# A change to a kernel

A Trainium2 kernel in Tile. Each change is traced through the code before it is run; then its result is given, and at the end why.

## The inputs

From the reference program:

~~~python
D_MODEL = 1024
BATCH = 1
SEQ = 512
DEPTH = 2
GRID_W = 64
CTX_LEN = 256
A_HEADS = 4
A_HD = 64
A_WIDTH = A_HEADS * 2 * A_HD
B_HEADS = 8
B_HD = 64
B_WIDTH = B_HEADS * B_HD
B_DECAY_RANK = 64
B_ICL_RANK = 64
B_GATE_RANK = 128
C_WIDTH = 512
N_BRANCH = 3
IN_SIZES = (A_WIDTH, A_WIDTH, A_WIDTH,
            B_WIDTH, B_WIDTH, B_WIDTH,
            B_DECAY_RANK, B_ICL_RANK, B_GATE_RANK,
            C_WIDTH, C_WIDTH, C_WIDTH,
            N_BRANCH * D_MODEL)
N_IN = 3 * A_WIDTH + 3 * B_WIDTH + B_DECAY_RANK + B_ICL_RANK + B_GATE_RANK + 3 * C_WIDTH + N_BRANCH * D_MODEL
N_EXPERTS = 16
EXPERT_FF = 1024
CAPACITY_FACTOR = 2
ROPE_THETA = 10000.0
Q_BLOCK = 128
NORM_EPS = 1e-6
GN_EPS = 64e-5
kernel_name = "hybrid_diffusion_trunk"
~~~

The reference program's inputs, by name, type and shape:

~~~text
x: float32 [1, 512, 1024]
c: float32 [1, 1024]
ctx: float32 [1, 256, 1024]
c_ctx: float32 [1024]
norm1_g: float32 [2, 1024]
norm2_g: float32 [2, 1024]
ada_w: float32 [2, 1024, 6144]
ada_b: float32 [2, 6144]
w_in: float32 [2, 1024, 7936]
q_norm_g: float32 [2, 64]
k_norm_g: float32 [2, 64]
diff_lambda: float32 [2, 4, 64]
diff_subln_g: float32 [2, 128]
rwkv_conv_w: float32 [2, 3, 1536]
rwkv_w0: float32 [2, 2, 512]
rwkv_w_up: float32 [2, 2, 64, 512]
rwkv_a0: float32 [2, 2, 512]
rwkv_a_up: float32 [2, 2, 64, 512]
rwkv_g_up: float32 [2, 128, 512]
rwkv_k_k: float32 [2, 512]
rwkv_k_a: float32 [2, 512]
rwkv_r_k: float32 [2, 8, 64]
rwkv_ln_g: float32 [2, 512]
rwkv_ln_b: float32 [2, 512]
conv_w: float32 [2, 3, 512]
w_branch: float32 [2, 3, 512, 1024]
w_out: float32 [2, 1024, 1024]
router_w: float32 [2, 1024, 16]
exp_w1: float32 [2, 16, 1024, 1024]
exp_w3: float32 [2, 16, 1024, 1024]
exp_w2: float32 [2, 16, 1024, 1024]
~~~

## The kernel

This version passes the check below. Parts that the changes do not touch are left out, as marked.

~~~python
import math
from collections import deque
from contextlib import ExitStack, nullcontext
import concourse.bass as bass
import concourse.tile as tile
from concourse import mybir
from concourse.masks import make_identity
F32 = mybir.dt.float32
F32R = mybir.dt.float32r
F16 = mybir.dt.float16
BF16 = mybir.dt.bfloat16
I32 = mybir.dt.int32
AF = mybir.ActivationFunctionType
ALU = mybir.AluOpType
AX = mybir.AxisListType
PSUM = bass.MemoryType.PSUM
DRAM = bass.MemoryType.DRAM
P = 128
D = 1024
KT = 8
SEQ = 512
# ... lines 22 to 25 left out
NE = 16
CL = SEQ // 8
CC = CTX // 8
HD = 64
# ... lines 30 to 46 left out
def seg_chunks(n):
    s = int(n >= 4)
    a, b = chunks(n)
    return s, a - 4 * s, b - 4 * s, 4 + 4 * s
# ... lines 51 to 53 left out
class Trunk:
# ... lines 55 to 62 left out
    def pe(self, op, *a, **k):
        if not self.ordered:
            return op(*a, **k)
        with self.tc.issue_after(self.last) if self.last is not None else nullcontext():
# ... lines 67 to 73 left out
    def mm_group(self, out_lhsT_rhs):
        first = None
        for o, a, b in out_lhsT_rhs:
            if first is None:
# ... lines 78 to 95 left out
    def load_w(self, src, row0, nk, col0, ncol, pool=None):
# ... lines 97 to 104 left out
        self.lo_eng.tensor_tensor(lo, raw, hi.bitcast(F32), ALU.subtract)
        return hi, lo
    def unit(self, col, full, use, end=None, hp=None):
        tc, hp = self.tc, self.fill_hp if hp is None else hp
        with tc.high_priority(hp):
            hi, lo = self.load_w(self.i["w_in"][self.l], 0, KT, col, P)
        yield 0.0
        pairs = ((hi, self.hhi), (hi, self.hlo), (lo, self.hhi))
        for a, n in ((CTX, SEQ), (0, CTX))[:2 if full else 1]:
            ps = self.psmm.tile([P, 512], F32, name="pw", tag="fl", bufs=self.mm_bufs["fl"])
            for k in range(KT):
                for j, (w, h) in enumerate(pairs):
                    self.mm(ps[:, :n], w[:, k], h[:, k, a:a + n], k == 0 and j == 0, k == KT - 1 and j == 2)
                    if k == KT - 1 and j == 2:
                        with tc.high_priority(hp):
                            use(a, n, ps[:, :n])
                    yield n / 2400
        if end:
            with tc.high_priority(hp):
                end()
    def piece(self, l, g, k, t):
# ... lines 126 to 135 left out
        yield 0.0
# ... lines 137 to 144 left out
        yield 0.9
    def put(self, gen, n_raw=1, n_w=1, at=None):
        u = {"gen": gen, "raw": n_raw, "w": n_w, "loaded": False, "done": False}
        if at is None:
# ... lines 149 to 152 left out
    def need(self, u):
        while not u["done"]:
# ... lines 155 to 166 left out
    def spend(self, t):
        self.due += t
        while self.due > 0 and self.units:
# ... lines 170 to 174 left out
            if c is None:
# ... lines 176 to 195 left out
    def masks(self, mk):
# ... lines 197 to 220 left out
        for l in range(6):
            blk(a, l + 1)
            blk(b, l)
            v.tensor_tensor(a, a, b, ALU.subtract)
# ... lines 225 to 262 left out
    def scale(self, l, n, m, r):
        a = self.L[l]
        g = a["cols"][:, r:r + KT][:, None].to_broadcast([P, 2, KT])
# ... lines 266 to 307 left out
    def ada_load(self, l, g, pool, tag, bufs=1):
# ... lines 309 to 319 left out
    def row_bcast(self, dst, rows, c, w, ps, tag):
        for j in range(2):
            pb = ps.tile([P, 512], F32, name="pb", tag=tag)
            r = 32 * (c + j) + w
            self.mm(pb, self.ident[:, r:r + 1].to_broadcast([P, P]), rows, True, True)
            self.nc.scalar.activation(dst[:, j * 512:(j + 1) * 512], pb, AF.Copy)
    def norm_rows(self, npool, xs, s):
# ... lines 327 to 333 left out
        rstd = self.rsqrt(npool, ss, [P, nb], f"nr{s}")
        for b in range(nb):
            xn = self.xn[b0 + b] = npool.tile([P, D], F32, name=f"xn{b0 + b}")
            v.tensor_scalar(xn, xs[b0 + b], rstd[:, b:b + 1], None, ALU.mult)
    def norm_T(self, npool, ps, xs, seg):
        nc, v = self.nc, self.nc.vector
        b0, nb = SEGB[seg]
        s, n = 1 - seg, nb * P
        for k in range(KT):
            pt = ps.tile([P, 4, P], F32, name="nt", tag="nt")
            for b in range(nb):
                self.tr(pt[:, b], xs[b0 + b][:, k * P:(k + 1) * P])
            src = pt[:, :nb].rearrange("p b t -> p (b t)")
            sc, sh = self.s1[:, s, k:k + 1], self.sh1[:, s, k:k + 1]
            hi = self.hhi[:, k, b0 * P:b0 * P + n]
            lo = self.hlo[:, k, b0 * P:b0 * P + n]
            h = npool.tile([P, 512], F32, name="nh", tag="nh", bufs=3)[:, :n]
            nc.scalar.activation(h, src, AF.Identity, bias=sh, scale=sc)
            if False:
                nc.scalar.activation(hi, h, AF.Copy)
            else:
                v.tensor_copy(hi, h)
            (nc.gpsimd if k % 2 == 1 else v).tensor_tensor(lo, h, hi.bitcast(F32), ALU.subtract)
    def x_src(self, l, b):
        if l:
            return self.xd[b * P:(b + 1) * P, :]
        if b < 2:
            return self.i["ctx"][0, b * P:(b + 1) * P, :]
        return self.i["x"][0, (b - 2) * P:(b - 1) * P, :]
    def conv_evac(self, dst, j, a, n, ps):
        nc = self.nc
        w = [self.cols[:, R_CONV + 12 * t + j:R_CONV + 12 * t + j + 1] for t in range(3)]
        nc.scalar.activation(dst[:, a:a + n], ps, AF.Copy, scale=w[1])
        nc.vector.scalar_tensor_tensor(
            dst[:, a + 1:a + n], ps[:, 0:n - 1], w[0], dst[:, a + 1:a + n], ALU.mult, ALU.add
        )
        nc.vector.scalar_tensor_tensor(
            dst[:, a:a + n - 1], ps[:, 1:n], w[2], dst[:, a:a + n - 1], ALU.mult, ALU.add
        )
    @staticmethod
    def two(v, a, b):
        if b > a:
            return v[:, a:b + 1:b - a]
        return v[:, a:(b - 1 if b else None):b - a]
    def mm_n(self, ps, lhsT, rhs, full):
        self.mm(ps[0], lhsT, rhs[:, CTX:], True, True)
        if full:
            self.mm(ps[1][:, :CTX], lhsT, rhs[:, :CTX], True, True)
    def banks(self, full=True):
        bank = lambda n: self.psmm.tile([P, 512], F32, name=n, tag="mm", bufs=self.mm_bufs["mm"])
        a, b = bank("ba"), bank("bb") if full else None
        return a, b
    def bank(self):
        return self.psmm.tile([P, 512], F32, name="bk", tag="mm", bufs=self.mm_bufs["mm"])
    def lora(self, full):
        nc, rp = self.nc, self.rp
        self.wal = rp.tile([P, N], F32, name="wal", tag="wal", bufs=1)
        self.sgl = rp.tile([P, N], F32, name="sgl", tag="sgl", bufs=1)
        self.ups = rp.tile([P, 2, P], F32, name="ups")
        def decay(a, n, ps):
            nc.scalar.activation(self.wal[0:64, a:a + n], ps[0:64], AF.Tanh)
            nc.vector.tensor_copy(self.wal[64:128, a:a + n], ps[64:128])
        def gate(a, n, ps):
            g = self.sgl[:, a:a + n]
            nc.scalar.activation(g, ps, AF.Tanh, scale=0.5)
            nc.vector.tensor_scalar(g, g, 0.5, 0.5, ALU.mult, ALU.add)
        return self.unit(C_WL, True, decay), self.unit(C_GL, full, gate)
    def pair(self, p, full):
        nc, rp = self.nc, self.rp
        v = nc.vector
        q = type("Pair", (), {})()
        q.p, q.win, q.gup, q.u = p, {}, None, {}
        q.kk, q.vt, q.D, q.a, q.bv, q.y = ([None, None] for _ in range(6))
        def load():
            for d in range(2):
                cs = slice(p * P, (p + 1) * P)
                nc.sync.dma_start(self.ups[0:64, d], self.i["rwkv_w_up"][self.l, d, :, cs])
                nc.sync.dma_start(self.ups[64:128, d], self.i["rwkv_a_up"][self.l, d, :, cs])
        def proj(name, col, j, whole):
            def use(a, n, ps):
                if getattr(q, name, None) is None:
                    setattr(q, name, rp.tile([P, N], F32, name="p" + name, tag="p" + name, bufs=2))
                self.conv_evac(getattr(q, name), j, a, n, ps)
            return self.unit(col + p * P, whole, use, hp=self.prep_hp)
        q.key = lambda: proj("k", C_RK, 4 + p, True)
        q.value = lambda: proj("v", C_RV, 8 + p, True)
# ... lines 420 to 425 stand in the diff
            sq = rp.tile([P, SEQ], F32, name="sq", tag="t512", bufs=2)
            kkc = self.cols[:, R_KK + p:R_KK + p + 1]
            nc.scalar.activation(sq[:, :n], q.k[:, a:a + n], AF.Square, scale=kkc)
            yield
            pss = self.psmm.tile([P, nb, 2], F32, name="pss", tag="mm", bufs=self.mm_bufs["mm"])
            for b in range(nb):
                self.mm(pss[:, b], sq[:, b * P:(b + 1) * P], self.bones[:, 0:128:64], True, True)
            ss = rp.tile([P, 4, 2], F32, name="kss", tag="kss")[:, :nb]
            v.tensor_scalar(ss, pss, 1e-24, None, ALU.max)
            rn = self.rsqrt(rp, ss, [P, nb, 2], f"kr{s}")
# ... lines 436 to 441 stand in the diff
            v.scalar_tensor_tensor(kk, q.k[:, a:a + n], kkc, ps[:, :n], ALU.mult, ALU.mult)
# ... lines 443 to 448 stand in the diff
            yield
        def rates(s):
            b0, nb = SEGB[s]
            a, n, nch = b0 * P, nb * P, 2 * nb
            D = q.D[s] = rp.tile([P, 2, nch, 65], F32, name="D", tag=f"D{s}")
            ta = q.a[s] = rp.tile([P, 2, n], F32, name="a", tag=f"a{s}")
            if s == 0:
                q.f = rp.tile([P, 2, NCH], F32, name="f", tag="f", bufs=2)
                q.lm = rp.tile([P, 2, NCH], F32, name="lm", tag="lm")
            nc.gpsimd.memset(D[:, 0, :, 0:1], 0.0)
            nc.gpsimd.memset(D[:, 1, :, 64:65], 0.0)
            for d in range(2):
                w0, a0 = self.w0h[:, 4 * d + p:4 * d + p + 1], self.a0h[:, 4 * d + p:4 * d + p + 1]
                ps = self.bank()
                self.mm(ps[:, :n], self.ups[0:64, d], self.wal[0:64, a:a + n], True, True)
                sig = D[:, d, :, 1 - d:65 - d]
                nc.scalar.activation(
                    sig, ps[:, :n].rearrange("p (c i) -> p c i", i=64), AF.Tanh, bias=w0, scale=0.5
                )
                v.tensor_scalar(sig, sig, 0.5, 0.5, ALU.mult, ALU.add)
                flat = D[:, d].rearrange("p c x -> p (c x)")
                m = self.scan0[:, :nch].rearrange("p c x -> p (c x)")
                if d:
                    flat = flat[:, ::-1]
                v.tensor_tensor_scan(flat, m, flat, 0.0, ALU.mult, ALU.add)
                yield
                ps = self.bank()
                self.mm(ps[:, :n], self.ups[64:128, d], self.wal[64:128, a:a + n], True, True)
                nc.scalar.activation(ta[:, d], ps[:, :n], AF.Tanh, bias=a0, scale=0.5)
                v.tensor_scalar(ta[:, d], ta[:, d], 0.5, 0.5, ALU.mult, ALU.add)
                yield
            n0 = 2 * b0
            f, lm = q.f[:, :, n0:n0 + nch], q.lm[:, :, n0:n0 + nch]
            for d in range(2):
                o = slice(None, None, 1 - 2 * d)
                nc.gpsimd.tensor_copy(lm[:, d], D[:, d, o, 32])
                v.tensor_tensor(
                    D[:, d, o], D[:, d, o], lm[:, d, :, None].to_broadcast([P, nch, 65]), ALU.subtract
                )
                nc.gpsimd.tensor_copy(f[:, d], D[:, d, o, 64 - 64 * d])
            x = slice(max(n0 - 1, 0), n0 + nch - 1)
            nc.gpsimd.tensor_tensor(q.f[:, :, x], q.f[:, :, x], q.lm[:, :, x.start + 1:x.stop + 1], ALU.add)
            nc.scalar.activation(q.f[:, :, x], q.f[:, :, x], AF.Exp, scale=S_DEC)
        def bonus(s):
            b0, nb = SEGB[s]
            a, n = b0 * P, nb * P
            if full or s:
                self.need(q.u["receptance"])
                if q.gup is None:
                    q.gup = rp.tile([P, P], F32, name="gup", tag="gup")
                    nc.sync.dma_start(q.gup, self.i["rwkv_g_up"][self.l, :, p * P:(p + 1) * P])
                t = q.bv[s] = rp.tile([P, n], F32, name="bv", tag=f"bv{s}")
                nc.gpsimd.tensor_tensor(t, q.a[s][:, 0], q.a[s][:, 1], ALU.add)
                nc.scalar.activation(
                    t, t, AF.Identity, bias=self.c02[:, p:p + 1], scale=self.c1[:, p:p + 1]
                )
                v.tensor_tensor(t, t, q.k[:, a:a + n], ALU.mult)
                rkc = self.cols[:, R_RK + p:R_RK + p + 1]
                v.scalar_tensor_tensor(t, q.r[:, a:a + n], rkc, t, ALU.mult, ALU.mult)
                yield
                ps = self.bank()
                self.mm(ps[:, :n], self.bones, t, True, True)
                v.tensor_tensor(t, ps[:, :n], q.v[:, a:a + n], ALU.mult)
                yield
        q.load = load
        q.removal, q.rows, q.rates, q.bonus = removal, rows, rates, bonus
        return q
    def requarter(self, src, nb, dst):
        nc = self.nc
        pt = self.psmm.tile([P, 4, P], F32, name="rq", tag="mm", bufs=self.mm_bufs["mm"])
        for b in range(nb):
            self.tr(pt[:, b], src[:, b * P:(b + 1) * P])
        for c in range(2):
            for h in range(2):
                s = pt[64 * c:64 * c + 64, :nb, 64 * h:64 * h + 64]
                if h:
                    nc.scalar.activation(dst(c, h), s, AF.Copy)
                else:
                    nc.vector.tensor_copy(dst(c, h), s)
    def window(self, q, n, emit, kb):
        nc, rp, p = self.nc, self.rp, q.p
# ... lines 530 to 533 left out
        s, z0, z1, nch = seg_chunks(n)
        dd = self.two(q.D[s].rearrange("p d c x -> p (d c) x"), z0, nch + z1)
        th = self.two(q.a[s].rearrange("p d (c i) -> p (d c) i", i=64), z0, nch + z1)
# ... lines 537 to 539 left out
        ev = lambda t: t[:, 0:132].rearrange("p (d x) -> p d x", x=66)[:, :, 0:65]
        nc.scalar.activation(ev(e), dd, AF.Exp, scale=S_DEC)
        nc.scalar.activation(ev(e3), dd, AF.Exp, scale=-S_DEC)
# ... lines 543 to 558 left out
        yield
# ... lines 560 to 562 left out
        for h in range(2):
# ... lines 564 to 567 left out
            if n:
                f = q.f[hs, :, n - 1, None, None].to_broadcast([64, 2, nm, 64])
# ... lines 570 to 572 left out
        yield
# ... lines 574 to 583 left out
        if emit:
            hi = lambda t: t.rearrange("p d m (h i) -> p (d m) h i", h=2)
            in0 = ps[:, 1].rearrange("p d m i -> p (d m) i")[:, :, None].to_broadcast([P, 4, 2, 64])
            v.tensor_tensor(hi(g.sc), in0, hi(self.scm), ALU.mult)
        else:
            hi = lambda t: t[:, :, 0].rearrange("p d (h i) -> p d h i", h=2)
            in0 = ps[:, 1, :, 0, None].to_broadcast([P, 2, 2, 64])
            v.tensor_tensor(hi(g.sc), in0, hi(self.scm), ALU.mult)
        yield
# ... lines 593 to 604 left out
        nc.gpsimd.tensor_tensor(
            nb, g.sc[:, :, 0], self.ident[:, None].to_broadcast([P, 2, P]), ALU.add
        )
        yield
        x = xt = None
        for l in range(6):
# ... lines 611 to 615 left out
            if l == 0:
# ... lines 617 to 619 left out
                yield
                continue
            yield
            ps = prod()
            for d in range(2):
                self.mm(ps[:, d], wt[:, d], xt[:, d], True, True)
            if l < 5:
                ps2 = prod(1)
                for d in range(2):
                    self.mm(ps2[:, d], xt[:, d], wt[:, d], True, True)
                x = mat("xx")
                nc.scalar.activation(x, ps2, AF.Copy)
                xt = mat("xt")
            else:
                xt = mat("xtr", F32R, "xtr", 4)
            nc.scalar.activation(xt, ps, AF.Copy)
            if l < 5:
                yield
        g.xt = xt
    def value_rows(self, q, n):
        t = self.rp.tile([P, 2, 2, HD], F32, name="V", tag="V", bufs=3)
        s, z0, z1, _ = seg_chunks(n)
        for h in range(2):
            ho = slice(64 - 64 * h, 128 - 64 * h)
            self.nc.gpsimd.tensor_copy(t[ho, :, h], self.two(q.vt[s][ho], z0, z1))
        return t
    def chain(self, q, n, V, emit):
        nc, rp, tc = self.nc, self.rp, self.tc
        v = nc.vector
        g = q.win.pop(n)
        if n == 0:
            V = self.value_rows(q, 0)
            for h, hs in enumerate(HALVES):
                nc.gpsimd.memset(V[hs, :, h], 0.0)
        last = n == NCH - 1
        out = None if last else self.value_rows(q, n + 1)
        if n and not last:
            sf = rp.tile([P, 2, HD], F32, name="sf", tag="sf")
            fc = q.f[:, :, n - 1]
            for h, hs in enumerate(HALVES):
                nc.gpsimd.tensor_tensor(
                    sf[hs], V[hs, :, h], fc[hs, :, None].to_broadcast([64, 2, HD]), ALU.mult
                )
        pz = self.psz.tile([P, 2, 2, HD], F32, name="pz", tag="z")
        zz, aa = pz[:, 0], pz[:, 1]
        for h, hs in enumerate(HALVES):
            for d in range(2):
                self.mma(zz[hs, d], g.sv[:, d, h, 0], V[:, d, h], d == 0)
        py = self.psz.tile([P, 2, 2, HD], F32, name="py", tag="y")
        pss, yy = py[:, 0], py[:, 1]
        r = rp.tile([P, 2, HD], F32R, name="zr", tag="zr", bufs=2)
        nc.scalar.activation(r, zz, AF.Copy)
        yield
        for d in range(2):
            self.mma(aa[:, d], g.xt[:, d], r[:, d])
        sa = rp.tile([P, 2, HD], F32, name="sa", tag="sa", bufs=2)
        nc.scalar.activation(sa, aa, AF.Copy)
        yield
        for d in range(2):
            self.mma(zz[:, d], g.sc[:, d, 0], sa[:, d])
        r = rp.tile([P, 2, HD], F32R, name="zr", tag="zr", bufs=2)
        v.tensor_tensor(r, zz, sa, ALU.subtract)
        if emit:
            for h, hs in enumerate(HALVES):
                for d in range(2):
                    self.mma(yy[hs, d], g.sv[:, d, h, 1], V[:, d, h], d == 0)
        yield
        for d in range(2):
            self.mma(aa[:, d], g.xt[:, d], r[:, d])
        for h, hs in enumerate(HALVES):
            v.tensor_copy(V[hs, :, h], aa[hs])
        if emit:
            sa = rp.tile([P, 2, HD], F32, name="sa", tag="sa", bufs=2)
            nc.scalar.activation(sa, aa, AF.Copy)
        yield
        if not last:
            for h, hs in enumerate(HALVES):
                for d in range(2):
                    self.mma(pss[hs, d], g.tok[:, d, h], V[:, d, h], d == 0 and not emit)
            for h, hs in enumerate(HALVES):
                if n:
# ... lines 701 to 706 stand in the diff
            s, z0, z1, nch = seg_chunks(n)
            if n % 4 == 0 and n < 8:
# ... lines 709 to 715 stand in the diff
        b0, nb = SEGB[s]
# ... lines 717 to 735 stand in the diff
        yt = rp.tile([P, SEQ], F32, name="yt", tag="t512", bufs=2)[:, :n]
        ytv = yt.rearrange("p (b c i) -> p b c i", c=2, i=64)
        self.requarter(ys.rearrange("p c x -> p (c x)"), nb, lambda c, h: ytv[64 * h:64 * h + 64, :, c])
        yield
        self.need(self.gate)
        pg = self.bank()[:, :n]
        self.mm(pg, q.gup, self.sgl[:, a:a + n], True, True)
        lng = self.cols[:, R_LNG + p:R_LNG + p + 1]
        v.scalar_tensor_tensor(yt, yt, lng, bv, ALU.mult, ALU.add)
        v.scalar_tensor_tensor(yt, yt, self.lnb2[:, p:p + 1], pg, ALU.add, ALU.mult)
        nc.sync.dma_start(self.ybd[p][:, a:a + n], yt)
    def rwkv_phase(self, full):
        nc, tc = self.nc, self.tc
        with ExitStack() as st:
            self.rp = st.enter_context(tc.tile_pool(reuse_waits="tile", name="rw", bufs=1))
            psrw = st.enter_context(tc.tile_pool(reuse_waits="tile", name="psrw", bufs=1, space=PSUM))
            self.slots = [psrw.tile([P, 512], F32, name=f"slot{j}") for j in range(3)]
            self.psmm = st.enter_context(tc.tile_pool(reuse_waits="tile", name="psmm", bufs=1, space=PSUM))
            self.psz = st.enter_context(tc.tile_pool(reuse_waits="tile", name="psz", bufs=1, space=PSUM))
            kb = [[self.rp.tile([P, 2, P], F32, name=f"{n}{a}") for n in ("kbd", "cbd")] for a in range(2)]
            for t in sum(kb, []):
                nc.gpsimd.memset(t, 0.0)
            self.mm_bufs = {"mm": 1, "fl": 2}
            self.units, self.raws, self.ws, self.due = [], [], [], 0.0
            pairs = [self.pair(p, full) for p in range(4)]
            decay, gate = self.lora(full)
            decay = self.put(decay)
            for f in ("key", "receptance", "value"):
                pairs[0].u[f] = self.put(getattr(pairs[0], f)())
            self.gate = self.put(gate)
            big, small = [], []
            for p in range(4):
                big += self.conv_branch(p, full)
            for j in range(KT):
                big += self.gates(j, full)
            todo = [(self.l, 1), (self.l, 2)] if self.l == 0 else []
            todo += [(self.l + 1, g) for g in range(3)] if full else []
            for t in todo:
                row = {}
                small += [self.piece(*t, k, row) for k in range(KT)]
            done = 0
            for n, u in enumerate(big):
                self.put(u)
                upto = (n + 1) * len(small) // len(big)
                for x in small[done:upto]:
                    self.put(x, 2, 0)
                done = upto
            gens, side = {}, deque()
# ... lines 784 to 796 stand in the diff
                at = 0.0
                for pos, _, gen, hp in sorted(ev, key=lambda e: e[:2]):
                    self.spend((pos - at) * dense)
                    at = pos
# ... lines 801 to 808 stand in the diff
            q = pairs[0]
            q.load()
# ... lines 811 to 817 stand in the diff
            for p, q in enumerate(pairs):
                nxt = pairs[p + 1] if p < 3 else None
                self.state = None
                when = {0: [q.bonus(0)], 2: [q.bonus(1)]}
                if p:
                    when[0].insert(0, self.readout(pairs[p - 1], 1))
                if full:
                    when[4] = [self.readout(q, 0)]
                if nxt:
                    for c, fs in self.PREP.items():
                        for f, a in fs:
                            when.setdefault(c, []).append(getattr(nxt, f)(a))
                    nxt.load()
                    for n, f in enumerate(("key", "receptance", "value")):
                        nxt.u[f] = self.put(getattr(nxt, f)(), at=n)
                for c in range(NCH):
                    n = p * NCH + c
                    side += when.get(c, ())
                    play(rate, self.chain(q, c, self.state, full or c >= 4), [(n + 1 + a, 5) for a in range(3)])
            side.append(self.readout(q, 1))
            play(rate, n_side=6)
            self.spend(1e9)
            self.ordered = False
    PREP = {
        3: (("rates", 0),), 6: (("removal", 0), ("rows", 0)), 8: (("rates", 1), ("removal", 1), ("rows", 1)),
    }
    hp = 9000
    prep_hp = 7500
    fill_hp = 4000
    win_hp = 4000
    def conv_branch(self, p, full):
        nc, rp = self.nc, self.rp
        v = nc.vector
        a0 = 0 if full else CTX
        cw = [self.cols[:, R_CW + 4 * t + p:R_CW + 4 * t + p + 1] for t in range(3)]
        t = {}
        def first(a, n, ps):
            if "cg" not in t:
                t["cg"] = rp.tile([P, N], F32, name="cg", tag="st0")
            nc.scalar.activation(t["cg"][:, a:a + n], ps, AF.Copy)
        def second(a, n, ps):
            cg = t["cg"]
            if "y" not in t:
                t["y"] = rp.tile([P, N], F32, name="cy", tag="st1")
            y = t["y"]
            v.tensor_tensor(cg[:, a:a + n], cg[:, a:a + n], ps, ALU.mult)
            nc.scalar.activation(y[:, a:a + n], cg[:, a:a + n], AF.Copy, scale=cw[1])
            v.scalar_tensor_tensor(
                y[:, a + 1:a + n], cg[:, a:a + n - 1], cw[0], y[:, a + 1:a + n], ALU.mult, ALU.add
            )
            v.scalar_tensor_tensor(
                y[:, a:a + n - 1], cg[:, a + 1:a + n], cw[2], y[:, a:a + n - 1], ALU.mult, ALU.add
            )
        def third(a, n, ps):
            v.tensor_tensor(t["y"][:, a:a + n], t["y"][:, a:a + n], ps, ALU.mult)
        def end():
            nc.sync.dma_start(self.ycd[p][:, a0:], t["y"][:, a0:])
        return [
            self.unit(C_CG + p * P, full, first),
            self.unit(C_XV + p * P, full, second),
            self.unit(C_BG + p * P, full, third, end),
        ]
    def gates(self, j, full):
        nc, rp = self.nc, self.rp
        a0 = 0 if full else CTX
        def one(b):
            t = {}
            def use(a, n, ps):
                if not t:
                    t["g"] = rp.tile([P, N], F32, name="gt", tag=f"st{b % 2}")
                nc.scalar.activation(t["g"][:, a:a + n], ps, AF.Tanh, scale=0.5)
            def end():
                nc.sync.dma_start(self.gd[b][j][:, a0:], t["g"][:, a0:])
            return self.unit(C_GATE + b * D + j * P, full, use, end)
        return [one(b) for b in range(3)]
    def attn_consts(self, ap):
        nc, i, l = self.nc, self.i, self.l
        v = nc.vector
        rt = ap.tile([P, 2, 4, HD], F32, name="rt")
        nc.sync.dma_start(rt, i["rope"].rearrange("t (b p) d -> p t b d", p=P))
        self.gain, self.rope = {}, {}
        for n in ("q", "k"):
            g = ap.tile([P, HD], F32, name=f"g_{n}")
            nc.sync.dma_start(g, i[f"{n}_norm_g"][l].partition_broadcast(P))
            r = ap.tile([P, 2, 4, HD], F32, name=f"r_{n}")
            v.tensor_tensor(r[:, 0], rt[:, 0], g[:, None].to_broadcast([P, 4, HD]), ALU.mult)
            for h in range(2):
                hs, ho = slice(32 * h, 32 * h + 32), slice(32 - 32 * h, 64 - 32 * h)
                v.tensor_tensor(
                    r[:, 1, :, hs], rt[:, 1, :, hs], g[:, None, ho].to_broadcast([P, 4, 32]), ALU.mult
                )
            self.gain[n], self.rope[n] = g, r
        lv = ap.tile([P, 4, HD], F32, name="lv")
        nc.sync.dma_start(lv.rearrange("p a b -> p (a b)"), i["diff_lambda"][l].rearrange("a b -> (a b)").partition_broadcast(P))
        pr = ap.tile([P, 2, HD], F32, name="lpr")
        v.tensor_tensor(pr, lv[:, 0:4:2], lv[:, 1:4:2], ALU.mult)
        e = ap.tile([P, 2], F32, name="le")
        v.tensor_reduce(e, pr, axis=AX.X, op=ALU.add)
        nc.scalar.activation(e, e, AF.Exp)
        self.nlam = ap.tile([P, 1], F32, name="nlam")
        v.tensor_tensor(self.nlam, e[:, 1:2], e[:, 0:1], ALU.subtract)
        v.tensor_scalar(self.nlam, self.nlam, -self.lam_init, None, ALU.add)
    def w_in_tm(self, col, blocks, evac):
        ws = [self.load_w(self.i["w_in"][self.l], 4 * P * j, 4, col, 256) for j in range(2)]
# ... lines 922 to 929 left out
    def qk_rows(self, n, hp, blocks):
# ... lines 931 to 933 left out
        x = ap.tile([P, NB, 4, HD], F32, name=f"x{n}", tag=f"x{n}", bufs=2)
        ss = ap.tile([P, NB, 4], F32, name="ass", tag="ass", bufs=2)
        def evac(b, pt):
            pv = pt.rearrange("p (m d) -> p m d", d=HD)
            sq = ap.tile([P, 4, HD], F32, name="asq", tag="asq", bufs=2)
            nc.scalar.activation(sq, pv, AF.Square)
            nc.scalar.activation(x[:, b], pv, AF.Copy)
            v.tensor_reduce(ss[:, b], sq, axis=AX.X, op=ALU.add)
        self.w_in_tm((C_Q if n == "q" else C_K) + 256 * hp, blocks, evac)
        s_ = ss[:, b0:]
        v.tensor_scalar(s_, s_, 1.0 / HD, NORM_EPS, ALU.mult, ALU.add)
        rn = self.rsqrt(ap, s_, [P, nb, 4], "ar")
        xb = x[:, b0:]
        v.tensor_tensor(xb, xb, rn[:, :, :, None].to_broadcast([P, nb, 4, HD]), ALU.mult)
        if b0 == 0:
            g = self.gain[n][:, None, None].to_broadcast([P, 2, 4, HD])
            v.tensor_tensor(x[:, 0:2], x[:, 0:2], g, ALU.mult)
        for b in range(2, NB):
            c, s = (self.rope[n][:, t, b - 2] for t in range(2))
            t = ap.tile([P, 4, HD], F32, name="rot", tag="rot", bufs=2)
            for h in range(2):
                hs, ho = slice(32 * h, 32 * h + 32), slice(32 - 32 * h, 64 - 32 * h)
                nc.gpsimd.tensor_tensor(
                    t[:, :, hs], x[:, b, :, ho], s[:, None, hs].to_broadcast([P, 4, 32]), ALU.mult
                )
            v.tensor_tensor(x[:, b], x[:, b], c[:, None].to_broadcast([P, 4, HD]), ALU.mult)
            v.tensor_tensor(x[:, b], x[:, b], t, ALU.add)
        return x
    def attention(self, full):
        nc, tc = self.nc, self.tc
        v = nc.vector
        with ExitStack() as st:
# ... lines 966 to 975 left out
            for hp in range(2):
                xk = self.qk_rows("k", hp, list(range(NB)))
                xq = self.qk_rows("q", hp, qb)
                xv = ap.tile([P, NB, 256], F32, name="xv", tag="xv", bufs=2)
                self.w_in_tm(C_V + 256 * hp, range(NB), lambda b, pt: nc.scalar.activation(xv[:, b], pt, AF.Copy))
                for h2 in range(2):
                    h = 2 * hp + h2
                    kT = ap.tile([P, N], F32, name="kT", tag="kT", bufs=2)
                    for b0, nb in ((0, 2), (2, 4)):
                        for src, dst in ((xk, None), (xq, qp)):
                            if dst is not None and b0 < qb[0]:
# ... lines 987 to 992 left out
                            if dst is None:
# ... lines 994 to 999 left out
                    for b in qb:
                        nk = CTX if b < 2 else N
                        ps_ = []
                        for m in range(2):
# ... lines 1004 to 1011 left out
                            v.tensor_reduce(mx, sc[:, :nk], axis=AX.X, op=ALU.max)
                            v.tensor_scalar(mx, mx, -(HD ** -0.5), None, ALU.mult)
                            pr = ap.tile([P, N], F32, name="pr", tag=f"pr{m}", bufs=2)
                            sm = ap.tile([P, 1], F32, name="sm", tag="sm", bufs=4)
                            nc.scalar.activation(
                                pr[:, :nk], sc[:, :nk], AF.Exp, bias=mx, scale=HD ** -0.5, accum_out=sm
# ... lines 1018 to 1054 left out
    def merge(self, gp, full):
# ... lines 1056 to 1059 left out
        with ExitStack() as st:
            mp = st.enter_context(tc.tile_pool(reuse_waits="tile", name="mg", bufs=1))
            self.psrt = self.rst.enter_context(
                tc.tile_pool(reuse_waits="tile", name="rtps", bufs=2, space=PSUM, side="right"))
# ... lines 1064 to 1072 left out
            with tc.tile_pool(reuse_waits="tile", name="br", bufs=2, side="right") as bp:
                for b, src in branches:
                    hl = bp.tile([P, 2, 4, nt], F32R, name="yhl", tag="hl")
                    hi, lo = hl[:, 0], hl[:, 1]
                    for p in range(4):
# ... lines 1078 to 1080 left out
                        v.tensor_tensor(lo[:, p], y, hi[:, p].bitcast(F32), ALU.subtract)
                    for jp in range(4):
                        wh, wl = self.load_w(self.i["w_branch"][l, b], 0, 4, jp * 256, 256)
                        for j2 in range(2):
# ... lines 1085 to 1100 left out
                            if b == 0:
                                hi_, lo_ = mhi[j], mlo[j] = mt(F32R, "mhi"), mt(F32R, "mlo")
                                nc.scalar.activation(hi_, m[j], AF.Copy)
                                v.tensor_tensor(lo_, m[j], hi_.bitcast(F32), ALU.subtract)
# ... lines 1105 to 1111 left out
            self.xq = self.xst.enter_context(tc.tile_pool(reuse_waits="tile", name="xq", bufs=1, side="right"))
            self.xn = {b: self.xq.tile([P, D], F32, name=f"xn{b}", tag="xn", bufs=len(order) + 1) for b in order}
            self.rt = self.rst.enter_context(tc.tile_pool(reuse_waits="tile", name="rt", bufs=1, side="right"))
            wo = st.enter_context(tc.tile_pool(reuse_waits="tile", name="wo", bufs=1, side="right"))
# ... lines 1116 to 1120 left out
            for half, blocks in ((0, lat), (1, lat), (1, ctx), (0, ctx))[:4 if full else 2]:
                if blocks is not ctx or half == 0:
# ... lines 1123 to 1128 left out
                for b in blocks:
# ... lines 1130 to 1141 left out
                    if blocks is lat and half:
# ... lines 1143 to 1148 left out
                if blocks is lat and half:
# ... lines 1150 to 1153 left out
    def routing(self, full):
# ... lines 1155 to 1158 left out
        for s in range(2 if full else 1):
            nc.vector.tensor_tensor(rws[:, s], rw, self.s2[:, s, :, None].to_broadcast([P, KT, NE]), ALU.mult)
        pt = self.psmm.tile([P, 2, NE], F32, name="psh", tag="mm", bufs=self.mm_bufs["mm"])
        self.mm_group([
            (pt[:, s], self.sh2[:, s, k:k + 1].to_broadcast([P, P]), rw[:, k])
# ... lines 1164 to 1170 left out
    def route(self, b, pool):
# ... lines 1172 to 1176 left out
        for j in range(2):
# ... lines 1178 to 1183 left out
            for q in range(4):
                w = self.rws[:, s, 4 * j + q]
                if first is None:
# ... lines 1187 to 1194 left out
    def router(self, s, mp):
# ... lines 1196 to 1200 left out
        bc = lambda t: t[:, :, None].to_broadcast([P, n, NE])
        v.tensor_reduce(mx, lg, axis=AX.X, op=ALU.max)
        v.tensor_tensor(a, lg, bc(mx), ALU.subtract)
        nc.scalar.activation(a, a, AF.Exp)
        v.tensor_reduce(sm, a, axis=AX.X, op=ALU.add)
        v.reciprocal(sm, sm)
        v.tensor_tensor(a, a, bc(sm), ALU.mult)
# ... lines 1208 to 1227 left out
    def experts(self, full):
# ... lines 1229 to 1233 left out
        with ExitStack() as st:
# ... lines 1235 to 1251 left out
            for b in self.xs:
# ... lines 1253 to 1255 left out
                (nc.gpsimd if b in (2, 3) else v).tensor_tensor(xlo[b], self.xn[b], xhi[b].bitcast(F32), ALU.subtract)
# ... lines 1257 to 1290 left out
    def gather(self, grp, full, streams, post, aff, xhi, xlo):
# ... lines 1292 to 1298 left out
        for b in range(4):
            v.tensor_tensor(
                gl[:, b], self.iota[:, None].to_broadcast([P, 4, CL]),
                post[0][:, b, es, None].to_broadcast([P, 4, CL]), ALU.is_equal,
            )
        if full:
            gc = ep.tile([P, 2, 4, CC], F32R, name="gc", tag="gc")
            g.gct = ep.tile([P, CTX], F32R, name="gtc", tag="gtc", bufs=2)
            for b in range(2):
                v.tensor_tensor(
                    gc[:, b], self.iota[:, None, :CC].to_broadcast([P, 4, CC]),
                    post[1][:, b, es, None].to_broadcast([P, 4, CC]), ALU.is_equal,
# ... lines 1311 to 1350 left out
    def load_e(self, name, ge, c):
        w = self.ew.pop((name, ge, c), None)
        if w is None:
# ... lines 1354 to 1408 left out
        py = self.psy.tile([P, 512], F32, name="py", tag="py")
# ... lines 1410 to 1443 left out
    def scatter(self, y, gcol, g2r, gt, b0, nb, by_block=False):
# ... lines 1445 to 1447 left out
        for nh in range(2):
# ... lines 1449 to 1452 left out
            (v if by_block else self.ylo_eng[nh]).tensor_tensor(lo, yn, hi.bitcast(F32), ALU.subtract)
# ... lines 1454 to 1497 left out
    def layer(self, l, full):
# ... lines 1499 to 1501 left out
        with ExitStack() as st:
            self.wp = pool(st, "w", 2)
            hp = pool(st, "hT")
            self.hhi, self.hlo = (hp.tile([P, KT, N], F32R, name=n) for n in ("hhi", "hlo"))
# ... lines 1506 to 1540 left out
        self.xp = pool(self.xst, "xp", side="right")
# ... lines 1542 to 1553 left out
def rope_tables():
    import numpy as np
    half = HD // 2
# ... lines 1557 to 1560 left out
    ang = np.concatenate([r[:, None] * inv, c[:, None] * inv], axis=-1).astype(np.float32)
# ... lines 1562 to 1578 left out
~~~

## The check

Each version is built for the chip and then run in the instruction-level simulator with its race detector on. The run must end, and the outputs must be finite and agree with the reference within bounds. A version can fail by a data race, a semaphore race, a deadlock, NaN or inf, wrong values, a read of memory that it has not written, or a refusal by the build. The simulator fills memory that was never written with NaN and refuses most reads of bytes that still belong to an earlier tile. Tile gives a tile its slot at its first write; tiles of one tag take their slots in the order in which the code first writes them, while other ready work may be reordered; a deadlock over slots is found when the kernel is built.

## Change 1, to the kernel above

~~~diff
--- before.py
+++ after.py
@@ -420,6 +420,7 @@
         q.receptance = lambda: proj("r", C_R, p, full)
         def removal(s):
             self.need(q.u["key"])
+            yield
             b0, nb = SEGB[s]
             a, n = b0 * P, nb * P
             kk = q.kk[s] = rp.tile([P, n], F32, name="kk", tag=f"kk{s}")
@@ -436,6 +437,7 @@
             rnb = rp.tile([P, 4, 2, 64], F32, name="rnb", tag="t512", bufs=2)[:, :nb]
             v.tensor_copy(rnb, rn[:, :, :, None].to_broadcast([P, nb, 2, 64]))
             yield
+            yield
             ps = self.bank()
             for b in range(nb):
                 self.mm(ps[:, b * P:(b + 1) * P], rnb[:, b], self.ident, True, True)
@@ -443,6 +445,7 @@
             yield
         def rows(s):
             self.need(q.u["value"])
+            yield
             b0, nb = SEGB[s]
             vt = q.vt[s] = rp.tile([P, 2 * nb, HD], F32, name="vt", tag=f"vt{s}")
             self.requarter(q.v[:, b0 * P:], nb, lambda c, h: vt[64 - 64 * h:128 - 64 * h, c::2])
@@ -701,6 +704,8 @@
                     v.tensor_tensor(out[hs, :, h], pss[hs], sf[hs], ALU.add)
                 else:
                     v.tensor_copy(out[hs, :, h], pss[hs])
+        self.state = out
+        yield
         if emit:
             for d in range(2):
                 self.mma(yy[:, d], g.sc[:, d, 1], sa[:, d])
@@ -709,7 +714,6 @@
                 q.y[s] = rp.tile([P, 2, nch, HD], F32, name="y", tag=f"y{s}")
             ysl = self.two(q.y[s].rearrange("p d c x -> p (d c) x"), z0, nch + z1)
             nc.scalar.activation(ysl, yy, AF.Copy)
-        self.state = out
     def readout(self, q, s):
         nc, rp, p = self.nc, self.rp, q.p
         v = nc.vector
@@ -717,19 +721,24 @@
         a, n, nch = b0 * P, nb * P, 2 * nb
         y, bv = q.y[s], q.bv[s]
         m_ = rp.tile([P, 2, 8], F32, name="mu", tag="mu")[:, :, :nch]
-        bc = lambda t: t[:, :, :, None].to_broadcast([P, 2, nch, HD])
-        v.tensor_reduce(m_, y, axis=AX.X, op=ALU.add)
-        v.tensor_scalar(m_, m_, 1.0 / HD, None, ALU.mult)
-        v.tensor_tensor(y, y, bc(m_), ALU.subtract)
+        bc = lambda t: t[:, :, None].to_broadcast([P, nch, HD])
         var = rp.tile([P, 2, nch], F32, name="var", tag=f"var{s}")
-        sq = rp.tile([P, 8, HD], F32, name="ysq", tag="t512", bufs=2)
         for d in range(2):
+            v.tensor_reduce(m_[:, d], y[:, d], axis=AX.X, op=ALU.add)
+            yield
+            v.tensor_scalar(m_[:, d], m_[:, d], 1.0 / HD, None, ALU.mult)
+            v.tensor_tensor(y[:, d], y[:, d], bc(m_[:, d]), ALU.subtract)
+            yield
+            sq = rp.tile([P, 8, HD], F32, name="ysq", tag="t512", bufs=2)
             nc.scalar.activation(sq[:, :nch], y[:, d], AF.Square)
             v.tensor_reduce(var[:, d], sq[:, :nch], axis=AX.X, op=ALU.add)
+            yield
         v.tensor_scalar(var, var, 1.0 / HD, GN_EPS, ALU.mult, ALU.add)
         rstd = self.rsqrt(rp, var, [P, 2, nch], f"gr{s}")
-        v.tensor_tensor(y, y, bc(rstd), ALU.mult)
         ys = y[:, 0]
+        for d in range(2):
+            v.tensor_tensor(y[:, d], y[:, d], bc(rstd[:, d]), ALU.mult)
+            yield
         nc.gpsimd.tensor_tensor(ys, ys, y[:, 1], ALU.add)
         yield
         yield
@@ -784,13 +793,18 @@
             def part(gen, hp):
                 with tc.high_priority(hp):
                     return next(gen, side) is not side
+            def aside(hp):
+                while side and not part(side[0], hp):
+                    side.popleft()
             def play(dense, chain=None, windows=(), n_side=3):
-                ev = [(j / 5, 0, chain, self.hp) for j in range(5 if chain else 0)]
+                ev = [(t, 0, chain, self.hp) for t in ((0, 0.2, 0.4, 0.6, 0.8, 0.95) if chain else ())]
                 for a, m in windows:
                     if a >= 4 * NCH:
                         continue
                     if a not in gens:
                         q, c = pairs[a // NCH], a % NCH
+                        while q.vt[seg_chunks(c)[0]] is None:
+                            aside(self.prep_hp)
                         gens[a] = self.window(q, c, full or c >= 4, kb[c % 2])
                     ev += [((j + 0.5) / m, 1 + a, gens[a], self.win_hp) for j in range(m)]
                 ev += [((j + 0.3) / n_side, 0, None, self.prep_hp) for j in range(n_side)]
@@ -801,8 +815,7 @@
                     if gen:
                         part(gen, hp)
                     else:
-                        while side and not part(side[0], hp):
-                            side.popleft()
+                        aside(hp)
                 self.spend((1 - at) * dense)
             start, rate = self.fills
             self.ordered, self.last = True, None
@@ -811,7 +824,7 @@
             self.need(decay)
             self.due = 0.0
             side += [q.rates(0), q.removal(0), q.rows(0)]
-            play(start[0], n_side=9)
+            play(start[0], n_side=14)
             side += [q.rates(1), q.removal(1), q.rows(1)]
             for j in range(3):
                 play(start[1], windows=[(a, 5) for a in range(j + 1)])
~~~

### Trace

1. Hunks in order.
 - `removal(s)`: a `yield` after `self.need(q.u["key"])`.
 - `removal`: a second `yield` after `rnb` (tag `t512`).
 - `rows(s)`: a `yield` after its `need`.
 - `chain`: `self.state = out` and a `yield` before the last `yy` matmuls. They use `g.sc`, `sa` and PSUM tag `y`.
 - `chain`: the old `self.state = out` at the end goes.
 - `readout`: mean, variance and scaling run per `d`, with new yields; `sq` (tag `t512`) is taken twice.
 - `play`: new helper `aside`, six chain events, a loop that drains `side` until `q.vt[...]` exists.
 - `play`: the side branch calls `aside(hp)`.
 - First fill: `n_side=9` becomes 14.

2. Chain steps. The yields come after the first `zr`, after `sa`, after the second `zr`, after the `V` copy and after `self.state = out`. That is five, so six `next` calls exhaust the generator, and the tuple has six times, 0 to 0.95. `self.state` is set in the event at 0.8, before `play` returns, so the next `self.chain(q, c, self.state, ...)` receives it. Enough events.

3. Is `g.sc` or `sa` replaced before the late read at 0.95? A window has 15 steps over three plays. Its `sc` is written in its third step, at 0.5 of its first play, where chunks n to n+3 are already live together. No `sc` write lies between 0.8 and 0.95. The next `sa` comes in the next chain, after the late read in code order. PSUM tag `y` is next written in chain n+1, later in the ordered PE stream. The start flag still sits on the first group in the bank (`d == 0 and not emit` for `pss`). Tile serializes the same-bank accesses of vector and PE. Closed.

4. Readout operands. `m_[:, d]` is [P, nch] and `y[:, d]` is [P, nch, 64]; `bc` gives [P, nch, 64]. `var[:, d]` and `rstd[:, d]` are [P, nch]. Each operand is SBUF on vector or scalar. `m_[:, d]` is written by the reduce before it is scaled and read. `sq` is written by Square, read by the reduce, then dead, so two slots suffice in the sequential `side` queue. Legal and initialised.

5. Side steps per generator, now: `rates` 4 yields, `removal` 5, `rows` 2, `bonus` 2. `readout` has 3 per `d`, so 6; then 2 in the scaling loop; then two after the gpsimd add and one after `requarter`. The total is 11. One `aside` call makes one yield; when a generator ends, the same call pops it and moves on to the next.

6. Initial fill. `play(start[0], n_side=14)` serves 4+5+2 = 11 yields plus the finish, so `vt[0]` exists before window 0. The segment-1 generators need 11 yields. Three plays give 9 events and chain play 0 gives 3 more, so `vt[1]` exists before window 4 is created in play 1. Closed.

7. Can the new `while` spin on an empty `side`? At c = 9 the first window of the next pair is created. Side holds the remainder of `readout(q, 0)`, then `removal(0)`, `rows(0)` and the segment-1 work, so draining reaches the write of `vt[0]`. The nine events of plays 9 to 11 then take `rates(1)` (4) and `removal(1)` (5). In the next pair's play 0, `rows(1)` sets `vt[1]`, before chunk 4 is requested in play 1. It terminates.

8. Does a delayed step collide with a one-slot tag? With `full`, in a middle pair, play 0 has two `rows` events, and the previous pair's `readout(..., 1)` uses events 3 to 13. Its last read of `y1`, in `requarter`, is event 13, at 0.1 of play 4. Chain 4 writes the new `y1` at 0.95 of play 4, later in code order. The next pair's `vt1` is written after the current chain's last `value_rows` at n = 10. `ups` is last used by `rates(1)`, before the following `nxt.load()`. `gup` is taken by `bonus`, queued behind the old readout. None collides.

9. Last pair, p = 3. There is no `nxt`, so side runs out of work well before play 11. After the loop come:
`side.append(self.readout(q, 1))`
`play(rate, n_side=6)`
`self.spend(1e9)`
The diff leaves this 6 alone. Before the change readout had 3 yields and needed 4 events, so 6 were enough. It now needs 12.

10. The six events by hand: event 1 reduces `y[:, 0]`; 2 scales and subtracts; 3 writes `var[:, 0]`; 4, 5 and 6 do the same for d = 1. After event 6 the generator stands at the yield that follows `v.tensor_reduce(var[:, d], ...)`. The `rsqrt`, the scaling, the direction sum, `requarter`, the gate matmul and `nc.sync.dma_start(self.ybd[p][:, a:a + n], yt)` have not been traced.

11. Does anything resume it? `self.spend(1e9)` loops on `self.units`, which are filled by `put`; the readout generator is only in `side`. `side` is local to `rwkv_phase`, and `self.ordered = False` is the last line. There is no `chain` or window in that `play` to trigger the new drain. So `ybd[3]`, columns 256 to 767, receives no DMA. `readout(q, 0)` covers only columns 0 to 255, and only when `full`; pairs 0 to 2 write their own `ybd[p]`.

12. Who reads those bytes? `merge` walks `for b, src in branches` and `for p in range(4)`, splitting each `y` into hi and lo parts. The load lines are left out, but the three branch outputs are what it combines, so `ybd[3]` for the latent tokens is its input. In layer 0 nobody has written them. They are NaN-filled DRAM, and the branch matmuls and all latent rows depend on them.

13. Forecast: steps 2 to 8 close. Step 10 fails on every schedule, because the instructions are never emitted; no wait or race is involved. The first thing met should be a read of never-written `ybd[3]`. NaN in the output is the same fault seen later, and a stale finite value is less likely.

Verdict before the run: it reads memory that it has not written, or goes out of bounds (chance of passing: 4 in 100).

### Result

The version produced NaN or inf.

~~~text
NonfiniteError: ybd3_83 has 65536 nan elements, 66.66666666666666%
~~~

## Trying a fix

Step 10 found it, with steps 9 and 11: the 65536 nan elements of `ybd3_83` are 128 rows by 512 columns, two thirds of 768, exactly the unwritten latent part. The final `play` must supply at least 12 side events.

~~~diff
--- before.py
+++ after.py
@@ -849,5 +849,5 @@
                     play(rate, self.chain(q, c, self.state, full or c >= 4), [(n + 1 + a, 5) for a in range(3)])
             side.append(self.readout(q, 1))
-            play(rate, n_side=6)
+            play(rate, n_side=14)
             self.spend(1e9)
             self.ordered = False
~~~

The last readout has 11 yields, so its twelfth resumption emits the gate matmul and the store to `ybd[3]`; 14 events leave two spare, which find `side` empty and do nothing. Pair 3's earlier side work, about 30 yields, fits the 36 events of its twelve plays. No tile or buffer is added. A fault in the tail or a later phase, hidden by the NaN, remains the main risk, but the counts make passing likely. Chance of passing: 88 in 100.

The patched version passed the check.

The run confirms that 14 events let the last `readout` reach its store, and that the rest of the change passes with it; the patched version was not run on a chip. The patch cures the fault and gives up no part of the change. The count stays a fixed number with two calls to spare, so three further yields before the store in `readout` would outgrow it again. The run does not test the forecast's count of about 30 earlier yields by itself.

## Why change 1 failed

The deciding rule comes from the code: a generator resumed too few times emits no more instructions, and no wait can supply them. Before the change `readout` had 3 yields, needed 4 calls and was given 6, which protected the store. A chip would be harmed too, since the store is missing from the program and those bytes keep whatever DRAM held (not run).

The trace in hindsight. The failing run bears out steps 9 to 11, but the verdict named another kind of failure: it expected a read of memory not written, and the check reported NaN elements, in the tensor that step 13 names. Step 12 rests on left-out load lines of `merge` and an unseen allocation of `ybd`. Step 3 rests on left-out buffer counts of `window`. Step 7 is false for the first pair in what `side` holds at c = 9: by the printed counts `readout(q, 0)`, where it runs, has ended in play 8 and `removal(0)` has begun. The loop still ends, because `rows(0)` has run or is still queued. The failing run alone left some of the doubts closed in steps 2 to 8 open; the patched version keeps that code and passed the check.

To carry over. When yields are added to a generator that a scheduler resumes a fixed number of times, count the yields before its last needed instruction, plus one, together with the yields of the work queued ahead of it, and compare the sum with the calls that remain.
